# A change to a kernel

A Trainium2 kernel in Tile for eight cores. Each change is traced through the code before it is run; then its result is given, and at the end why.

## The inputs

From the reference program:

~~~python
D_MODEL = 2048
BATCH = 1
SEQ = 128
DEPTH = 1
DEC_BATCH = 1
DEC_SEQ = 512
PAST_LEN = 256
GRID_W = 64
N_HEADS_A = 8
HEAD_K = 128
HEAD_V = 128
WIDTH_A = N_HEADS_A * HEAD_V
N_GROUPS_B = 8
GROUP_C = 128
WIDTH_B = N_GROUPS_B * GROUP_C
MIX_WIDTH = WIDTH_A + WIDTH_B
SGU_CHUNK = 128
DELTA_CHUNK = 64
SHORT_CONV = 5
FFN_CONV = 3
D_FF = 5632
N_MOD = 6
EPS = 1e-6
QK_WIDTH = N_HEADS_A * HEAD_K
QKV_WIDTH = 2 * QK_WIDTH + WIDTH_A
IN_OFFSETS = (QKV_WIDTH, QKV_WIDTH + WIDTH_A, QKV_WIDTH + WIDTH_A + 2 * N_HEADS_A,
              QKV_WIDTH + WIDTH_A + 4 * N_HEADS_A, QKV_WIDTH + WIDTH_A + 4 * N_HEADS_A + WIDTH_B)
P_IN = QKV_WIDTH + WIDTH_A + 4 * N_HEADS_A + 2 * WIDTH_B
kernel_name = "hybrid_gdn_gmlp_flow_step"
_first_inputs = setup_float32
_narrow_inputs = setup_float32
~~~

The reference program's inputs, by name, type and shape, before any split over the cores:

~~~text
x_prompt: bfloat16 [1, 128, 2048]
x_sample: bfloat16 [1, 512, 2048]
state_fwd: bfloat16 [1, 1, 8, 128, 128]
state_bwd: bfloat16 [1, 1, 8, 128, 128]
c: bfloat16 [1, 2048]
c_ctx: bfloat16 [2048]
w_ada: bfloat16 [1, 2048, 12288]
b_ada: bfloat16 [1, 12288]
norm1_w: bfloat16 [1, 2048]
w_in: bfloat16 [1, 2048, 6176]
conv_a_w: bfloat16 [1, 1, 5, 3072]
a_log: bfloat16 [1, 2, 8]
dt_bias: bfloat16 [1, 2, 8]
gdn_norm_w: bfloat16 [1, 128]
sgu_norm_w: bfloat16 [1, 1024]
sgu_w: bfloat16 [1, 8, 128, 128]
sgu_b: bfloat16 [1, 8, 128]
w_out: bfloat16 [1, 2048, 2048]
norm2_w: bfloat16 [1, 2048]
w_up: bfloat16 [1, 2048, 11264]
ffn_conv_w: bfloat16 [1, 3, 3, 11264]
ffn_conv_b: bfloat16 [1, 11264]
w_down: bfloat16 [1, 5632, 2048]
final_norm_w: bfloat16 [2048]
~~~

## The kernel

This version passes the check below. Parts that the changes do not touch are left out, as marked.

~~~python
from collections import deque
import ml_dtypes
import numpy as np
import concourse.bass as bass
from concourse import mybir
F32 = mybir.dt.float32
BF = mybir.dt.bfloat16
A = mybir.AluOpType
AF = mybir.ActivationFunctionType
AX = mybir.AxisListType.X
SP = {mybir.EngineType.SP}
ALLC = ("core_a", "core_b", "hbm")
GROUPS = [list(range(8))]
D = 2048
KT = 16
EPS = 1e-6
FF = 704
LEVELS = (1, 2, 4, 8, 16, 32, 64)
def input_shard_spec():
    return {
        "c": (None, ALLC),
        "c_ctx": (ALLC,),
# ... lines 23 to 31 left out
        "norm2_w": (None, ALLC),
        "final_norm_w": (ALLC,),
    }
def _consts():
    n = np.arange(128)
    p, f = n[:, None], n[None, :]
    ident = (p == f).astype(np.float32)
    cum = np.stack([(p <= f), (p >= f)], 1).astype(np.float32)
    big = np.float32(1e30)
    neg = np.stack(
        [
            np.where(f >= p, 0, -big),
            np.where(f < p, 0, big),
            np.where(f <= p, 0, -big),
            np.where(f > p, 0, big),
        ],
        1,
    ).astype(np.float32)
    mk = []
    for m in LEVELS:
        full = (p // (2 * m) == f // (2 * m)) & ((p // m) % 2 == 0) & ((f // m) % 2 == 1)
        odd = full.reshape(128, 64 // m, 2, m)[:, :, 1].reshape(128, 64)
        fullb = (p // (2 * m) == f // (2 * m)) & ((p // m) % 2 == 1) & ((f // m) % 2 == 0)
        even = fullb.reshape(128, 64 // m, 2, m)[:, :, 0].reshape(128, 64)
        mk.append(np.stack([odd, even], 1) * -1.0)
    mk = np.stack(mk, 1).astype(np.float32)
    ca = np.concatenate([ident, np.ones((128, 128), np.float32)], 1)
    cb = np.concatenate([cum.reshape(128, -1), neg.reshape(128, -1), mk.reshape(128, -1)], 1)
    return ca.astype(ml_dtypes.bfloat16), cb.astype(ml_dtypes.bfloat16)
def kernel(tc, ins, outs):
    nc = tc.nc
    te, ve, se, po, sy = nc.tensor, nc.vector, nc.scalar, nc.gpsimd, nc.sync
    def exchange(out, src, stream=None, **pat):
        with tc.collective(replica_groups=GROUPS, shared_outs=[out], sems=1, stream=stream) as cc:
            (recv,) = cc.sems
            inc = cc.remote_dma_broadcast_einops(out, src, remote_sem=recv, **pat)
            cc.wait_inc(recv, inc, acquire=[out])
    def gather(out, src, pattern="R p f -> S p R f", stream=None):
        exchange(out, src, stream, repeat=pattern)
    def alltoall(out, src, pattern="R p S f -> S p R f", stream=None):
        exchange(out, src, stream, rearrange=pattern)
    pid = nc.partition_id()
    ca_np, cb_np = _consts()
    ca_d = nc.inline_tensor(ca_np, name="csta")
    cb_d = nc.inline_tensor(cb_np, name="cstb")
    per_cm = tc.sbuf_pool(name="per", bufs=1)
    per = per_cm.__enter__()
    bg_cm = tc.sbuf_pool(name="bg", bufs=1, side="right")
    bg = bg_cm.__enter__()
    ps_cm = tc.psum_pool(name="ps", bufs=4)
    psp = ps_cm.__enter__()
    def at(kb, shape, dt, name, bufs=1):
        return bg.tile(shape, dt, name=name, offset=int(kb * 1024), bufs=bufs)
    def bank(tag="f", dt=F32):
        return psp.tile([128, 512 if dt == F32 else 1024], dt, name="ps_" + tag, tag=tag)
    ca = per.tile([128, 256], BF, name="ca")
    sy.dma_start(out=ca[:], in_=ca_d[:, :])
    ident, ones = ca[:, 0:128], ca[:, 128:256]
    stA, stB, stC, stD = (per.tile([128, 128], BF, name="st" + n) for n in "ABCD")
    for st_ in (stB, stA, stD, stC):
        ve.memset(st_[:], 0.0)
    def rows(ap):
        return ap.rearrange("(a p) -> a p", p=128)
    se.dma_start(out=stB[0:2, :], in_=rows(ins["c_ctx"][:]))
    se.dma_start(out=stB[2:4, :], in_=rows(ins["c"][0, :]))
    se.dma_start(out=stA[0:96, :], in_=rows(ins["b_ada"][0, :]))
    se.dma_start(out=stA[96:112, :], in_=rows(ins["norm1_w"][0, :]))
    se.dma_start(out=stA[112:114, :], in_=rows(ins["norm2_w"][0, :]))
    se.dma_start(out=stA[114:116, :], in_=rows(ins["final_norm_w"][:]))
    ada_src = ins["w_ada"][0].rearrange("(k p) n -> p k n", p=128)
    w_in = ins["w_in"][0].rearrange("(t p) n -> p t n", p=128)
    ada1 = at(20, [128, 2, 4096], BF, "ada1")
    m1 = at(20, [128, 64], F32, "m1")
    xt = [at(36 + 4 * i, [128, D], BF, f"x{i}") for i in range(5)]
    wab = per.tile([128, KT, 32], BF, name="wab")
    NCB = 256 + 512 + 7 * 128
    cb = per.tile([128, NCB], BF, name="cb")
    cum = cb[:, 0:256].rearrange("p (d i) -> p d i", d=2)
    negm = cb[:, 256:768]
    zmask = cb[:, 768:NCB].rearrange("p (l i) -> p l i", l=7)
    adb = per.tile([128, 2, 2], BF, name="adb")
    wq = at(20, [128, 3, KT, 128], BF, "wq")
    wt = at(36, [128, 2, KT, 128], BF, "wt")
    wu = at(32, [128, KT, 128], BF, "wu")
    st0 = per.tile([128, 2, 128], BF, name="st0")
    sguw = per.tile([128, 128], BF, name="sguw")
    sgub = per.tile([1, 128], BF, name="sgub")
    snw = per.tile([128, 128], BF, name="snw")
    xo = per.tile([128, 5, 256], BF, name="xo")
    ada2 = [at(56 + 8 * q, [128, 2, 2048], BF, f"ada2_{q}") for q in range(4)]
    wo = at(100, [128, KT, 256], BF, "wo")
    def load_x(i):
        sy.dma_start(out=xt[i][:], in_=ins["x_prompt"][0] if i == 0 else ins["x_sample"][0, (i - 1) * 128 : i * 128, :])
    def load_w(dst, col):
        sy.dma_start(out=dst, in_=w_in[:, :, bass.ds(col + pid * 128, 128)])
    mhalf = per.tile([128, 1], F32, name="mhalf")
    po.memset(mhalf[:], -0.5)
    epst = per.tile([128, 1], F32, name="epst")
    po.memset(epst[:], EPS)
    def rsqrt(out, src):
        return po.tensor_tensor(out, src, mhalf[0 : out.shape[0], :].to_broadcast([out.shape[0], out.shape[-1]]), op=A.pow)
    def rsqrt_act(out, src, scale):
        return se.activation(out, src, AF.Abs_reciprocal_sqrt, scale=scale, bias=epst[0 : out.shape[0], :])
    with tc.manual_schedule(engines=SP):
        for i in range(4):
            load_x(i)
        for h in range(2):
            sy.dma_start(out=ada1[:, :, h * 2048 : h * 2048 + 2048], in_=ada_src[:, :, h * 2048 : h * 2048 + 2048])
        load_x(4)
    pB = bank("f", BF)
    te.transpose(pB[:, 0:128], stB[:], ident)
    csil = per.tile([128, 2, 2], BF, name="csil")
    se.activation(csil[:].rearrange("p k v -> p v k"), pB[:, 0:4].rearrange("p (v k) -> p v k", v=2), AF.Silu)
    pA = bank("f", BF)
    te.transpose(pA[:, 0:128], stA[:], ident)
    colA = per.tile([128, 128], F32, name="colA")
    mods = per.tile([128, 96, 2], F32, name="mods")
    def ada_mm(wtile, lo, n, pm):
        for t in range(n):
            for k in range(2):
                te.matmul(
                    pm[:, (lo + t) * 2 : (lo + t) * 2 + 2],
                    lhsT=wtile[:, k, t * 128 : (t + 1) * 128],
                    rhs=csil[:, k, :],
                    start=k == 0,
                    stop=k == 1,
                )
    def mod_sum(lo, n, rec):
        o = mods[:, lo : lo + n].rearrange("p t v -> p (t v)")
        ve.tensor_reduce(o, rec.rearrange("p r f -> p f r"), axis=AX, op=A.add)
        ve.tensor_tensor(
            mods[:, lo : lo + n],
            mods[:, lo : lo + n],
            colA[:, lo : lo + n].unsqueeze(2).to_broadcast([128, n, 2]),
            op=A.add,
        )
    ssx = per.tile([128, 6], F32, name="ssx")
    rsx = per.tile([128, 6], F32, name="rsx")
    hT = at(0, [128, KT, 640], BF, "hT")
    hflat = hT[:].rearrange("p k t -> p (k t)")
    def ss_act(i, a, b, c):
        se.activation(hflat[:, i * D + a : i * D + b], xt[i][:, a:b], AF.Square, accum_out=ssx[:, c : c + 1])
    def ss_dve(i, a, b, c):
        ve.scalar_tensor_tensor(
            hflat[:, i * D + a : i * D + b], xt[i][:, a:b], 1.0, xt[i][:, a:b], A.mult, A.mult, accum_out=ssx[:, c : c + 1]
        )
    def rstd_x(i):
        ve.tensor_scalar(rsx[:, i : i + 1], ssx[:, i : i + 1], 1.0 / D, EPS, A.mult, A.add)
        rsqrt(rsx[:, i : i + 1], rsx[:, i : i + 1])
    def scale_x(i):
        ve.tensor_scalar(xt[i][:], xt[i][:], rsx[:, i : i + 1], None, A.mult)
    first = per.tile([1, 1], BF, name="first")
    first_f = per.tile([1, 1], F32, name="first_f")
    a1 = per.tile([128, 16, 2], F32, name="a1")
    mr1 = at(88, [128, 8, 64], F32, "mr1")
    pm = bank("f")
    ada_mm(ada1, 0, 32, pm)
    with tc.manual_schedule(engines={mybir.EngineType.DVE, mybir.EngineType.Activation}):
        ve.tensor_copy(first[:], ca[0:1, bass.ds(pid, 1)])
        ss_act(0, 0, D, 0)
        ss_dve(1, 0, D, 1)
        rstd_x(0)
        scale_x(0)
        rstd_x(1)
        ve.tensor_copy(colA[:], pA[:, 0:128])
        ss_act(2, 0, D, 2)
        ss_dve(3, 0, D, 3)
        scale_x(1)
        rstd_x(2)
        rstd_x(3)
        scale_x(2)
        scale_x(3)
        ve.tensor_copy(m1[:], pm[:, 0:64])
        ss_act(4, 0, 1024, 4)
        ss_dve(4, 1024, D, 5)
        ve.tensor_tensor(ssx[:, 4:5], ssx[:, 4:5], ssx[:, 5:6], op=A.add)
        rstd_x(4)
        scale_x(4)
        gather(mr1[:], m1[:])
        mod_sum(0, 32, mr1[:])
        ve.scalar_tensor_tensor(
            a1[:], mods[:, 16:32], 1.0, colA[:, 96:112].unsqueeze(2).to_broadcast([128, 16, 2]), A.add, A.mult
        )
    with tc.manual_schedule(engines=SP):
        load_w(wq[:, 1], 1024)
        sy.dma_start(out=wab[:], in_=w_in[:, :, 4096:4128])
        sy.dma_start(out=cb[:], in_=cb_d[:, :])
        sy.dma_start(out=adb[:, 0, :], in_=ins["a_log"][0].rearrange("d h -> (d h)").partition_broadcast(128))
        sy.dma_start(out=adb[:, 1, :], in_=ins["dt_bias"][0].rearrange("d h -> (d h)").partition_broadcast(128))
        for q in (1, 0, 2):
            sy.dma_start(
                out=stD[5 * q : 5 * q + 5, :], in_=ins["conv_a_w"][0, 0, :, bass.ds(q * 1024 + pid * 128, 128)]
            )
        sy.dma_start(out=stD[15:16, :], in_=ins["gdn_norm_w"][:, :])
        load_w(wq[:, 0], 0)
        load_w(wq[:, 2], 2048)
        for q in range(4):
            sy.dma_start(out=ada2[q][:], in_=ada_src[:, :, 4096 + q * 2048 : 6144 + q * 2048])
        fcw = ins["ffn_conv_w"][0].rearrange("a b n -> (a b) n")
        for h in range(2):
            base = h * 5632
            for t in range(9):
                sy.dma_start(
                    out=stC[h * 45 + t * 5 : h * 45 + t * 5 + 5, :], in_=rows(fcw[t, bass.ds(base + pid * FF, 640)])
                )
            sy.dma_start(out=stC[90:99, h * 64 : h * 64 + 64], in_=fcw[:, bass.ds(base + 640 + pid * FF, 64)])
            sy.dma_start(
                out=stC[99 + 5 * h : 104 + 5 * h, :], in_=rows(ins["ffn_conv_b"][0, bass.ds(base + pid * FF, 640)])
            )
            sy.dma_start(
                out=stC[109:110, h * 64 : h * 64 + 64], in_=ins["ffn_conv_b"][:, bass.ds(base + 640 + pid * FF, 64)]
            )
        load_w(wt[:, 0], 4128 + 1024)
        sy.dma_start(out=snw[:], in_=ins["sgu_norm_w"][0].partition_broadcast(128))
        sy.dma_start(out=sguw[:], in_=ins["sgu_w"][0, 0])
        sy.dma_start(out=sgub[:], in_=ins["sgu_b"][0])
        load_w(wt[:, 1], 3072)
        load_w(wu[:], 4128)
        sy.dma_start(out=st0[:, 0, :], in_=ins["state_fwd"][0, 0, 0])
        sy.dma_start(out=st0[:, 1, :], in_=ins["state_bwd"][0, 0, 0])
        sy.dma_start(
            out=wo[:], in_=ins["w_out"][0].rearrange("(t p) n -> p t n", p=128)[:, :, bass.ds(pid * 256, 256)]
        )
        sy.dma_start(out=xo[:, 0, :], in_=ins["x_prompt"][0, :, bass.ds(pid * 256, 256)])
        sy.dma_start(
            out=xo[:, 1:5, :],
            in_=ins["x_sample"][0].rearrange("(c p) n -> p c n", p=128)[:, :, bass.ds(pid * 256, 256)],
        )
    for t in range(KT):
        pt = bank("fg"[t % 2], BF)
        for i in range(5):
            te.transpose(pt[:, i * 128 : (i + 1) * 128], xt[i][:, t * 128 : (t + 1) * 128], ident)
        for v, lo, hi in ((0, 0, 128), (1, 128, 640)):
            if t % 5 in (1, 3):
                se.activation(
                    hT[:, t, lo:hi], pt[:, lo:hi], AF.Identity, scale=a1[:, t, v : v + 1], bias=mods[:, t, v : v + 1]
                )
            else:
                ve.tensor_scalar(
                    hT[:, t, lo:hi], pt[:, lo:hi], a1[:, t, v : v + 1], mods[:, t, v : v + 1], A.mult, A.add
                )
    CH = (0, 1, 4, 2, 3)
    GR = ((0, 1), (1, 3), (3, 5))
    xpad = at(136, [128, 3, 648], BF, "xpad")
    po.memset(xpad[:, :, 0:2], 0.0)
    po.memset(xpad[:, :, 130:134], 0.0)
    po.memset(xpad[:, :, 646:648], 0.0)
    ZT = []
    for g, (lo, hi) in enumerate(GR):
        n = hi - lo
        zall = at(108 + 4 * lo, [128, 2048 * n], BF, f"zt{g}")
        po.memset(zall[:], 0.0)
        zz = []
        o = 0
        for m in LEVELS:
            w_ = 2 * n * (128 + m)
            zz.append(zall[:, o : o + w_].rearrange("p (q f) -> p q f", q=2 * n))
            o += w_
        ZT.append(zz)
    XX = at(47.5, [128, 5, 2, 256], BF, "XX")
    po.tensor_copy(
        XX[:].rearrange("p c d (s f) -> p (c d s) f", s=2), ident.unsqueeze(1).to_broadcast([128, 20, 128])
    )
    def small(name, dt=F32, shape=(128, 5, 2)):
        return per.tile(list(shape), dt, name=name)
    zm = per.tile([128, 7, 2, 128], BF, name="zm")
    wabs = per.tile([128, KT, 4], BF, name="wabs")
    abt = per.tile([128, 5, 4], F32, name="abt")
    spt, sneg, srel, glog, beta, ebe, lnb = (
        small(n) for n in ("spt", "sneg", "srel", "glog", "beta", "ebe", "lnb")
    )
    ealog = small("ealog", shape=(128, 2))
    ghl = small("ghl", BF, (128, 2, 5, 2))
    gc, ngc, kdx, egl, egc, beg = (small(n) for n in ("gc", "ngc", "kdx", "egl", "egc", "beg"))
    E = per.tile([128, 5, 4, 128], BF, name="E")
    colB = per.tile([128, 16], F32, name="colB")
    gnw = per.tile([128, 1], F32, name="gnw")
    dconv = at(139.875, [128, 15, 128], BF, "dconv")
    kq = at(146.5, [128, 5, 256], BF, "kq")
    kn = at(128, [128, 5, 128], BF, "kn")
    qn = at(129.25, [128, 5, 128], BF, "qn")
    vb = at(130.5, [128, 5, 2, 128], BF, "vb")
    kbg = at(133, [128, 5, 2, 128], BF, "kbg")
    kqT = at(52.5, [128, 5, 256], BF, "kqT")
    vv = at(151.5, [128, 5, 128], BF, "vv")
    ssq, rqk = small("ssq"), small("rqk")
    ja = per.tile([128, 128], BF, name="ja")
    jk = per.tile([128, 128], BF, name="jk")
    colC = per.tile([128, 110], F32, name="colC")
    i32 = per.tile([128, 32], BF, name="i32")
    m2 = per.tile([128, 128], F32, name="m2")
    mo = per.tile([128, 4, 2, 2], F32, name="mo")
    a2 = per.tile([128, 2, 2], F32, name="a2")
    sg = per.tile([128, 5, 128], BF, name="sg")
    gsv = at(149, [128, 5, 128], BF, "gsv")
    uT = at(150.25, [128, 640], BF, "uT")
    sst = per.tile([128, 5], F32, name="sst")
    rsv = per.tile([128, 5], F32, name="rsv")
    ssr = per.tile([128, 8, 5], F32, name="ssr")
    swT = per.tile([128, 128], BF, name="swT")
    obT = per.tile([128, 640], BF, name="obT")
    svn = at(152.75, [128, 5, 128], BF, "svn")
    idf = per.tile([128, 128], F32, name="idf")
    sso = per.tile([128, 5], F32, name="sso")
    rso = per.tile([128, 5], F32, name="rso")
    oaS = [per.tile([128, n], BF, name=f"oaS{q}") for q, n in enumerate((128, 256, 256))]
    og = per.tile([128, 5, 128], BF, name="og")
    Sb = per.tile([128, 2, 4, 128], BF, name="Sb")
    sto = per.tile([128, 2, 128], BF, name="sto")
    xoT = at(42.25, [128, 2, 640], BF, "xoT")
    nth = [0]
    def scratch():
        nth[0] += 1
        return at(44 + nth[0] % 3, [128, 256], F32, f"th{nth[0]}")
    def silu2(dst, src, n):
        for a in range(0, n, 256):
            b = min(n, a + 256)
            th = scratch()
            se.activation(th[:, 0 : b - a], src[:, a:b], AF.Tanh, scale=0.5)
            ve.scalar_tensor_tensor(dst[:, a:b], th[:, 0 : b - a], 1.0, src[:, a:b], A.add, A.mult)
    fills = deque()
    def fill(n):
        while n > 0 and fills:
            fills.popleft()()
            n -= 1
    def fill_project(w, evac_s, evac_p):
        box = {}
        def sample(k):
            if k == 0:
                box["s"] = bank("f")
            for kk in (k, k + 1):
                te.matmul(
                    box["s"][:], lhsT=w[:, kk, :], rhs=hT[:, kk, 128:640], start=kk == 0, stop=kk == KT - 1
                )
            if k == KT - 2:
                evac_s(box["s"][:])
        def prompt(k):
            if k == 0:
                box["p"] = bank("f")
            for kk in range(k, k + 8):
                te.matmul(
                    box["p"][:, 0:128], lhsT=w[:, kk, :], rhs=hT[:, kk, 0:128], start=kk == 0, stop=kk == KT - 1
                )
            if k == KT - 8:
                evac_p(box["p"][:, 0:128])
        p_ = [lambda k=k: prompt(k) for k in range(0, KT, 8)]
        s_ = [lambda k=k: sample(k) for k in range(0, KT, 2)]
        return p_, s_
    def fill_tokmajor(w, evac):
        box = {}
        def piece(i, k):
# ... lines 383 to 392 left out
            if k == 8 and i == 0:
                evac(slice(0, 1), p[:, 0:128])
        return [[lambda i=i, k=k: piece(i, k) for i in c for k in (0, 8)] for c in ((0,), (1, 2, 3, 4))]
    def conv_in(j):
        p_, s_ = fill_project(
            wq[:, j],
            lambda p: se.copy(xpad[:, j, 134:646], p),
            lambda p: ve.tensor_copy(xpad[:, j, 2:130], p),
        )
        fills.extend(p_ + s_)
    def conv5(dst, i, j):
        off = 0 if i == 0 else 132 + (i - 1) * 128
        for s in range(5):
            te.matmul(
                dst, lhsT=xpad[:, j, off + s : off + s + 128], rhs=dconv[:, j * 5 + s, :], start=s == 0, stop=s == 4
            )
    def cols(ap, m, par):
        return ap.rearrange("p (b t m) -> p b t m", t=2, m=m)[:, :, par, :]
    def cols2(ap, m, par):
        return ap.rearrange("p d (b t m) -> p d b t m", t=2, m=m)[:, :, :, par, :]
    def compact(ap, m):
        return ap.rearrange("p d (b m) -> p d b m", m=m)
    def ATt(i, d):
        return E[:, i, 2 * d, :]
    def XT(i, d):
        return XX[:, CH.index(i), d, (1 - d) * 128 : (1 - d) * 128 + 128]
    ET = mybir.EngineType
    ordered = tc.manual_schedule(engines={ET.PE, ET.DVE, ET.Activation, ET.Pool})
    ordered.__enter__()
    ve.tensor_copy(
        wabs[:], wab[:].rearrange("p k (q h) -> p k q h", h=8)[:, :, :, bass.ds(pid, 1)].rearrange("p k q h -> p k (q h)")
    )
    ve.tensor_copy(zm[:], zmask.unsqueeze(2).to_broadcast([128, 7, 2, 128]))
# ... lines 426 to 437 left out
    pB2 = bank("g", BF)
    te.transpose(pB2[:, 0:128], stD[:], ident)
    ve.tensor_copy(abt[:].rearrange("p c q -> p (c q)"), pab[:, 0:20])
    ve.tensor_tensor(spt[:], abt[:, :, 0:2], adb[:, 1, :].unsqueeze(1).to_broadcast([128, 5, 2]), op=A.add)
# ... lines 442 to 455 left out
    ve.tensor_tensor(
        dconv[:],
        ident.unsqueeze(1).to_broadcast([128, 15, 128]),
        colB[:, 0:15].unsqueeze(2).to_broadcast([128, 15, 128]),
        op=A.mult,
# ... lines 461 to 481 left out
    def conv_kq(c):
        i = CH[c]
        pc = bank("g")
        conv5(pc[:, 0:128], i, 0)
        conv5(pc[:, 128:256], i, 1)
        silu2(kq[:, i, :], pc, 256)
    def decays(c):
        i = CH[c]
        pE = bank("f")
        te.matmul(pE[:], lhsT=ident, rhs=negm, start=True, stop=False)
        for d in range(2):
            for h in range(2):
# ... lines 494 to 509 left out
    def norm_a(g):
        lo, hi = GR[g]
        for c in range(lo, hi):
            i = CH[c]
            se.activation(ja[:], kq[:, i, 0:128], AF.Square, accum_out=ssq[:, c, 0:1])
            ve.scalar_tensor_tensor(
                jk[:], kq[:, i, 128:256], 1.0, kq[:, i, 128:256], A.mult, A.mult, accum_out=ssq[:, c, 1:2]
            )
        rg = rqk[:, lo:hi].rearrange("p c a -> p (c a)")
        ve.tensor_scalar(rg, ssq[:, lo:hi].rearrange("p c a -> p (c a)"), 4.0 * EPS, None, A.add)
        return rsqrt(rg, rg)
    def norm_b(g):
        for c in range(*GR[g]):
            i = CH[c]
            ve.tensor_scalar(kn[:, i, :], kq[:, i, 128:256], rqk[:, c, 1:2], None, A.mult)
            ve.tensor_scalar(qn[:, i, :], kq[:, i, 0:128], rqk[:, c, 0:1], 128.0**-0.5, A.mult, A.mult)
            pT = bank("g", BF)
            te.transpose(pT[:, 0:128], qn[:, i, :], ident)
            te.transpose(pT[:, 128:256], kn[:, i, :], ident)
            se.copy(kqT[:, i, :], pT[:, 0:256])
    def norm_c(g):
        for c in range(*GR[g]):
            i = CH[c]
            pG = bank("g")
            te.matmul(pG[:, 0:256], lhsT=kqT[:, i, 128:256], rhs=kqT[:, i, :], start=True, stop=True)
            Ei = E[:, i].rearrange("p (d f) t -> p d (f t)", f=2)
            ve.tensor_tensor(Ei, pG[:, 0:256].unsqueeze(1).to_broadcast([128, 2, 256]), Ei, op=A.mult)
    def conv_v(cs):
        p = bank("f")
        for n, i in enumerate(cs):
            conv5(p[:, n * 128 : (n + 1) * 128], i, 2)
        silu2(vv[:, cs[0] : cs[-1] + 1].rearrange("p c e -> p (c e)"), p, 128 * len(cs))
    box2 = {}
    def ada_piece(q, h):
        if q == 0 and h == 0:
            box2["pm"] = bank("f")
        for t in range(8 * h, 8 * h + 8):
            for k in range(2):
                o = (q * 16 + t) * 2
                te.matmul(
                    box2["pm"][:, o : o + 2],
                    lhsT=ada2[q][:, k, t * 128 : (t + 1) * 128],
                    rhs=csil[:, k, :],
                    start=k == 0,
                    stop=k == 1,
                )
        if q == 3 and h == 1:
            ve.tensor_copy(m2[:], box2["pm"][:, 0:128])
    fills.extend([lambda q=q, h=h: ada_piece(q, h) for q in range(4) for h in range(2)])
    kdec = at(136, [128, 5, 2, 128], BF, "kdec")
    qdec = at(138.5, [128, 5, 2, 128], BF, "qdec")
    qdT = at(141, [128, 5, 2, 128], BF, "qdT")
    nwT = at(143.5, [128, 5, 2, 128], BF, "nwT")
    def kbgs(g):
        for c in range(*GR[g]):
            for d in range(2):
                i = CH[c]
                po.tensor_scalar(kbg[:, i, d, :], kn[:, i, :], beg[:, i, d : d + 1], 0.0, A.mult, A.add)
    wup = {}
    def operands(c):
        i = CH[c]
        for d in range(2):
            po.tensor_scalar(vb[:, i, d, :], vv[:, i, :], beta[:, i, d : d + 1], 0.0, A.mult, A.add)
            po.tensor_scalar(kdec[:, i, d, :], kn[:, i, :], kdx[:, i, d : d + 1], 0.0, A.mult, A.add)
            if i:
                po.tensor_scalar(qdec[:, i, d, :], qn[:, i, :], egc[:, i, d : d + 1], 0.0, A.mult, A.add)
    def modulation():
        box2["mr2"] = at(20, [128, 8, 128], F32, "mr2")
        gather(box2["mr2"][:], m2[:])
        wup_src = ins["w_up"][0].rearrange("(t p) n -> p t n", p=128)
        for j in (3, 0, 1, 2):
            w_ = wup[j] = at(56 + 11 * j, [128, 4, 1408], BF, f"wup{j}")
            for o, c, n in ((0, 0, FF), (768, 5632, 640), (FF, 6272, 64)):
                sy.dma_start(
                    out=w_[:, :, o : o + n], in_=wup_src[:, 4 * j : 4 * j + 4, bass.ds(c + pid * FF, n)]
                )
    def ffn_conv_cols():
        pC_ = bank("g", BF)
        te.transpose(pC_[:, 0:128], stC[:], ident)
        ve.tensor_copy(colC[:], pC_[:, 0:110])
        for q in range(4):
            ve.tensor_copy(i32[32 * q : 32 * q + 32, :], ident[32 * q : 32 * q + 32, 32 * q : 32 * q + 32])
    fills.append(modulation)
    conv_in(2)
    fills.extend([lambda: conv_v((0,)), lambda: conv_v((1, 2)), lambda: conv_v((3, 4))])
    def evac_g(sl, p):
        n = (sl.stop - sl.start) * 128
        silu2(sg[:, sl].rearrange("p c e -> p (c e)"), p, n)
    def evac_sv(sl, p):
        se.activation(gsv[:, sl].rearrange("p c e -> p (c e)"), p, AF.Gelu_apprx_tanh)
        for i in range(sl.start, sl.stop):
            se.activation(ja[:], gsv[:, i, :], AF.Square, accum_out=sst[:, i : i + 1])
    def after_sv():
        gather(ssr[:], sst[:], stream="s")
    for part_ in fill_tokmajor(wt[:, 0], evac_sv):
        fills.extend(part_)
    fills.append(after_sv)
    g_p, g_s = fill_tokmajor(wt[:, 1], evac_g)
    u_p, u_s = fill_project(
        wu,
        lambda p: se.activation(uT[:, 128:640], p, AF.Gelu_apprx_tanh),
        lambda p: se.activation(uT[:, 0:128], p, AF.Gelu_apprx_tanh),
    )
    fills.extend(g_p + u_p)
    fills.append(ffn_conv_cols)
    n_late = len(g_s + u_s)
    fills.extend(g_s + u_s)
    def merge_a(li, m, g):
        lo, hi = GR[g]
        nq = 2 * (hi - lo)
        z = ZT[g][li]
        p1 = bank("g")
        for c in range(lo, hi):
            for d in range(2):
                par = 1 - d
                q = 2 * (c - lo) + d
                te.matmul(
                    p1[:, q * 64 : q * 64 + 64],
                    lhsT=E[:, CH[c], 2 * d + 1, :],
                    rhs=cols(XX[:, c, d, par * 128 : par * 128 + 128], m, par),
                    start=True,
                    stop=True,
                )
        ve.tensor_tensor(
            cols2(z[:, :, m : m + 128], m, 0),
            compact(p1[:, 0 : nq * 64].rearrange("p (q t) -> p q t", t=64), m),
            compact(zm[:, li].rearrange("p c (d t) -> p (c d) t", d=2)[:, 0:nq], m),
            op=A.mult,
        )
        return p1
    def merge_b(li, m, g, p1):
        lo, hi = GR[g]
        nq = 2 * (hi - lo)
        z = ZT[g][li]
        last = m == 64
        for c in range(lo, hi):
            q = 2 * (c - lo)
            zf, zb = z[:, q, 0:128], z[:, q + 1, m : m + 128]
# ... lines 648 to 655 left out
        if last:
            for s, d in ((1, 0), (0, 1)):
                xv = XX[:, lo:hi, d, s * 192 : s * 192 + 64]
                ve.tensor_tensor(xv, xv, pv_[:, s, 0 : hi - lo, d, :], op=A.add)
            return
        XS = XX[:, lo:hi].rearrange("p c d (s f) -> p (c d) s f", s=2)
        for s in range(2):
# ... lines 663 to 669 left out
    def sgu_a():
        ve.tensor_reduce(rsv[:], ssr[:].rearrange("p r f -> p f r"), axis=AX, op=A.add)
        ve.tensor_scalar(rsv[:], rsv[:], 1.0 / 1024, EPS, A.mult, A.add)
        rsqrt(rsv[:], rsv[:])
        pw_ = bank("f", BF)
        te.transpose(pw_[:, 0:128], sguw[:], ident)
        ve.tensor_copy(swT[:], pw_[:, 0:128])
    def sgu_b(ch):
        pmx = bank("f")
        n = len(ch) * 128
        c0 = ch[0] * 128
        for q, i in enumerate(ch):
            ve.scalar_tensor_tensor(svn[:, i, :], gsv[:, i, :], rsv[:, i : i + 1], snw[:], A.mult, A.mult)
            o = pmx[:, q * 128 : q * 128 + 128]
            te.matmul(o, lhsT=svn[:, i, :], rhs=swT[:], start=True, stop=False)
            te.matmul(o, lhsT=ones[0:1, :], rhs=sgub[:], start=False, stop=True)
        ve.tensor_tensor(obT[:, c0 : c0 + n], pmx[:, 0:n], uT[:, c0 : c0 + n], op=A.mult)
# ... lines 687 to 689 left out
    SETS = ((0, 128, 0), (128, 256, 1), (384, 256, 1))
    def out_mm(chunks, lo):
        po_ = bank("g")
        for c, i in enumerate(chunks):
# ... lines 694 to 703 left out
            se.activation(ja[:], o, AF.Square, accum_out=sso[:, lo + c : lo + c + 1])
        return po_
    def out_gate(po_, chunks, lo):
        for c, i in enumerate(chunks):
            ve.scalar_tensor_tensor(
                og[:, lo + c, :], po_[:, c * 128 : (c + 1) * 128], rso[:, lo + c : lo + c + 1], sg[:, i, :], A.mult, A.mult
            )
    def out_a(chunks, lo):
        po_ = out_mm(chunks, lo)
        hi = lo + len(chunks)
        rsqrt_act(rso[:, lo:hi], sso[:, lo:hi], 1.0 / 128)
        out_gate(po_, chunks, lo)
    def out_b(chunks, lo, dst):
        pto = bank("g", BF)
        for c, i in enumerate(chunks):
            te.transpose(pto[:, c * 128 : (c + 1) * 128], og[:, lo + c, :], ident)
        ve.tensor_scalar(dst, pto[:, 0 : len(chunks) * 128], gnw[:], None, A.mult)
    stream = ("a", "b", "a")
    oaG = {}
    obg = {}
    xm = [per.tile([128, 2, n], BF, name=f"xm{q}") for q, n in enumerate((130, 256, 256))]
    rsB, h2, sqs, wbanks, ssgs = {}, {}, {}, {}, {}
    def ob_part(si):
        N = SETS[si][1]
        for t in range(2):
            pb = wbanks[si, t] = bank("f")
            for r in range(8):
                te.matmul(
                    pb[:, 0:N], lhsT=wo[:, 8 + r, t * 128 : (t + 1) * 128], rhs=obg[si][:, r], start=r == 0, stop=False
                )
    def oa_part(si):
# ... lines 735 to 738 left out
                te.matmul(
                    pb[:, 0:N], lhsT=wo[:, r, t * 128 : (t + 1) * 128], rhs=oaG[si][:, r, :], start=False, stop=r == 7
                )
            xc = x1[:, t, c0 : c0 + N]
            ve.scalar_tensor_tensor(xc, pb[:, 0:N], mo[:, 0, t, v : v + 1], xoT[:, t, c0 : c0 + N], A.mult, A.add)
            if t == 0:
                se.mul(xm[si][:, t, 0:N], xc, a2[:, t, v : v + 1])
            else:
                ve.tensor_scalar(xm[si][:, t, 0:N], xc, a2[:, t, v : v + 1], None, A.mult)
        M = N + 2 if si == 0 else N
        h2[si] = at((154, 116.25, 108)[si], [128, 8, 2, M], BF, f"h2_{si}")
        gather(
            h2[si][:].rearrange("p r t f -> p r (t f)"),
            xm[si][:].rearrange("p t f -> p (t f)"),
            stream=("b", "a", "b")[si],
        )
        sqs[si] = at((148.5, 146.5, 147.5)[si], [128, 2, N], BF, f"sq{si}")
        se.activation(sqs[si][:], x1[:, :, c0 : c0 + N], AF.Square)
    def rstd_gather(si):
        nt = SETS[si][1] // 128
        pss = bank("g")
        for c in range(nt):
            for t in range(2):
                te.matmul(
                    pss[:, c : c + 1],
                    lhsT=sqs[si][:, t, c * 128 : (c + 1) * 128],
                    rhs=ones[:, 0:1],
                    start=t == 0,
                    stop=t == 1,
                )
        ssl = per.tile([128, nt], F32, name=f"ssl{si}")
        se.copy(ssl[:], pss[:, 0:nt])
        ssgs[si] = per.tile([128, 8, nt], F32, name=f"ssg{si}")
        gather(ssgs[si][:], ssl[:], stream=("s", "s", None)[si])
    def rstd_bcast(si):
        nt = SETS[si][1] // 128
        rsl = per.tile([128, nt], F32, name=f"rsl{si}")
        ve.tensor_reduce(rsl[:], ssgs[si][:].rearrange("p r f -> p f r"), axis=AX, op=A.add)
        rsqrt_act(rsl[:], rsl[:], 1.0 / D)
        pbc = bank("g")
        for c in range(nt):
            te.matmul(
                pbc[:, c * 128 : (c + 1) * 128],
                lhsT=rsl[:, c : c + 1].to_broadcast([128, 128]),
                rhs=idf[:],
                start=True,
                stop=True,
            )
        rsB[si] = at((34.5, 52.5, 53.5)[si], [128, nt * 128], F32, f"rsB{si}")
        ve.tensor_copy(rsB[si][:], pbc[:, 0 : nt * 128])
    biasC = per.tile([128, 11, 2], F32, name="biasC")
    padsP = at(158.25, [128, 11, 130], BF, "padsP")
    pd = {}
    def pgrid(ct):
        return pd["s"][:, ct, :].rearrange("p (r f) -> p r f", r=10)
    ORDER = (4, 9, 10, 0, 1, 2, 3, 5, 6, 7, 8)
    cnt = [0]
    def wcols(k, ct):
        o = ct * 128 if ct < 5 else 640 if ct == 10 else 768 + (ct - 5) * 128
        return wup[k // 4][:, k % 4, o : o + 128]
    def up(si, ct):
        N = SETS[si][1]
        M = N + 2 if si == 0 else N
        ps_ = bank("f" if ct % 2 else "g")
        for k in range(KT):
            te.matmul(
                ps_[:, 0:M], lhsT=wcols(k, ct), rhs=h2[si][:, k // 2, k % 2, :], start=k == 0, stop=k == KT - 1
            )
        cnt[0] += 1
        if si == 0:
            ve.tensor_copy(biasC[:, ct, :], ps_[:, 128:130])
            ts = at(169.25 + 0.5 * (cnt[0] % 4), [128, 128], F32, f"ts{cnt[0]}")
        else:
            ts = at(100 + cnt[0] % 4, [128, 256], F32, f"ts{cnt[0]}")
        ins_ = ve.tensor_tensor(ts[:], ps_[:, 0:N], rsB[si][:], op=A.mult)
        if si == 0:
            se.activation(padsP[:, ct, 1:129], ts[:], AF.Identity, bias=biasC[:, ct, 0:1])
        else:
            se.activation(
                pgrid(ct)[:, 4 * si - 3 : 4 * si + 1, 1:65],
                ts[:].rearrange("p (r f) -> p r f", r=4),
                AF.Identity,
                bias=biasC[:, ct, 1:2],
            )
        return ins_.ins
    dgp = at(24, [128, 11, 9, 32], BF, "dgp")
    pfills = deque()
    def pfill(n):
        while n > 0 and pfills:
            pfills.popleft()()
            n -= 1
    def diag(ct):
        if ct < 10:
            w_ = colC[:, 0:90].rearrange("p (h t c) -> p h t c", h=2, c=5)[:, ct // 5, :, ct % 5]
        else:
            w_ = colC[:, 90:99]
        po.tensor_tensor(
            dgp[:, ct],
            i32[:].unsqueeze(1).to_broadcast([128, 9, 32]),
            w_.unsqueeze(2).to_broadcast([128, 9, 32]),
            op=A.mult,
        )
    pfills.extend([lambda ct=ct: diag(ct) for ct in range(11)])
    def bcol(blocks, name):
        b = per.tile([128, 4], F32, name=name)
        def row(i):
            for cg, ct in blocks[i]:
                po.tensor_copy(
                    b[32 * cg : 32 * cg + 32, i : i + 1], colC[32 * i : 32 * i + 32, 99 + ct : 100 + ct]
                )
        pfills.extend([lambda i=i: row(i) for i in range(4)])
        return b
    TAIL = (
        ((0, 4), (1, 10), (2, 9)),
        ((0, 4), (1, 10), (2, 9)),
        ((0, 4), (2, 9), (3, 10)),
        ((0, 4), (2, 9), (3, 10)),
    )
    GATE = tuple(tuple((j, j) for j in range(4)) for _ in range(4))
    VAL = tuple(tuple((j, 5 + j) for j in range(4)) for _ in range(4))
    bT, bG, bV = bcol(TAIL, "bT"), bcol(GATE, "bG"), bcol(VAL, "bV")
    po.memset(padsP[:, :, 0:1], 0.0)
    po.memset(padsP[:, :, 129:130], 0.0)
    held = deque()
    def slot(g, li, n=0):
        p1 = merge_a(li, LEVELS[li], g)
        flush()
        held.append((li, LEVELS[li], g, p1))
        fill(n)
    def flush():
        while held:
            merge_b(*held.popleft())
    conv_kq(0)
    norm_a(0)
    conv_kq(1)
    conv_kq(2)
    norm_a(1)
    conv_kq(3)
    conv_kq(4)
    norm_b(0)
    decays(0)
    norm_a(2)
    fill(1)
    norm_c(0)
    decays(1)
    norm_b(1)
    slot(0, 0, 1)
    decays(2)
    flush()
    fill(1)
    kbgs(1)
    norm_b(2)
    norm_c(1)
    slot(0, 1)
    decays(3)
    fill(1)
    flush()
    kbgs(2)
    decays(4)
    norm_c(2)
    slot(0, 2, 2)
    for n, (g, li) in enumerate(
        ((1, 0), (2, 0), (0, 3), (1, 1), (2, 1), (0, 4), (1, 2), (2, 2), (0, 5), (1, 3), (2, 3), (0, 6), (1, 4))
    ):
        slot(g, li, 2 if n < 3 else 3)
        if 5 <= n <= 9:
            operands(n - 5)
        if n == 10:
            own = bass.ds(pid * 2, 2)
            ve.tensor_reduce(
                mo[:].rearrange("p m t v -> p m (t v)"),
                box2["mr2"][:].rearrange("p r (m f) -> p m f r", m=4)[:, :, bass.ds(pid * 4, 4), :],
                axis=AX,
                op=A.add,
# ... lines 913 to 945 left out
    for i in CH[1:]:
        pQ = bank("g", BF)
        for d in range(2):
            te.transpose(pQ[:, d * 128 : d * 128 + 128], qdec[:, i, d, :], ident)
        se.copy(qdT[:, i].rearrange("p d t -> p (d t)"), pQ[:, 0:256])
    slot(1, 6, 2)
# ... lines 952 to 954 left out
    for t in range(2):
        px = bank("f", BF)
        for i in range(5):
            te.transpose(px[:, i * 128 : (i + 1) * 128], xo[:, i, t * 128 : (t + 1) * 128], ident)
        ve.tensor_copy(xoT[:, t, :], px[:, 0:640])
    ve.tensor_copy(idf[:], ident)
    for i in CH[1:]:
        pw = bank("g")
# ... lines 963 to 1023 left out
    pfill(4)
    for ct in ORDER[1:5]:
        up(0, ct)
    ob_part(1)
    oa_part(1)
# ... lines 1029 to 1035 left out
    pfill(99)
    for ct in ORDER[8:]:
        up(0, ct)
    ordered.__exit__(None, None, None)
    str_ = at(149, [128, 8, 256], BF, "str")
    gather(str_[:], sto[:].rearrange("p d e -> p (d e)"), stream="s")
    for d in range(2):
        sy.dma_start(out=outs[2 + d][0, 0].rearrange("h k e -> k h e"), in_=str_[:, :, d * 128 : d * 128 + 128])
    wdn = at(0, [128, 6, D], BF, "wdn")
    wd = ins["w_down"][0]
    def load_wdn(after):
        def load(k, p, n, row):
            x = sy.dma_start(out=wdn[p : p + n, k, :], in_=wd[row : row + n, :])
            tc.add_manual_dep(
                x.ins,
                after.name,
                mybir.DependencyInfo(mybir.DependencyClass.Sync, mybir.DependencyReason.DATA),
                reason="behind the exchanges",
            )
# ... lines 1055 to 1061 left out
    CS = ((0, 128), (128, 192), (320, 320))
    actT = at(45, [128, 6, 640], BF, "actT")
    def conv(blocks, si):
        pcs = [bank("f") for _ in range(4)]
        order = [(i, cg, ct) for i in range(4) for cg, ct in blocks[i]]
        r0, nr = ((1, 0), (0, 3), (3, 5))[si]
        for tap in range(9) if si else range(3, 6):
            dy, dx = tap // 3, tap % 3
            for i, cg, ct in order:
                r = slice(32 * i, 32 * i + 32)
                te.matmul(
                    pcs[i][32 * cg : 32 * cg + 32, 0 : CS[si][1]],
                    lhsT=dgp[r, ct, tap, :],
                    rhs=pgrid(ct)[r, r0 + dy : r0 + dy + nr, dx : dx + 64] if si else padsP[r, ct, dx : dx + 128],
                    start=tap == (0 if si else 3),
                    stop=tap == (8 if si else 5),
                    tile_position=(32 * i, 32 * cg),
                    skip_group_check=True,
                )
        return pcs
    gts = {}
    def conv_tail(si):
        c0, N = CS[si]
        pcs = conv(TAIL, si)
        base = (165.25, 116.25, 119.25)[si]
        u_ = N / 512
        gtl = at(base + 4 * u_, [128, 2, N], BF, f"gtl{si}")
        gt5 = [at(base + (6 + q) * u_, [128, N], BF, f"gt5{si}_{q}") for q in range(2)]
        c = slice(c0, c0 + N)
        for i in range(4):
# ... lines 1092 to 1108 left out
    def conv_gate(si):
        c0, N = CS[si]
        gts[si] = at((165.25, 116.25, 119.25)[si], [128, 4, N], BF, f"gts{si}")
        pcs = conv(GATE, si)
        for i in range(4):
            se.activation(gts[si][:, i, :], pcs[i][:, 0:N], AF.Silu, bias=bG[:, i : i + 1])
    def conv_val(si):
        c0, N = CS[si]
        pcs = conv(VAL, si)
        for i in range(4):
            ve.scalar_tensor_tensor(
                actT[:, i, c0 : c0 + N], pcs[i][:, 0:N], bV[:, i : i + 1], gts[si][:, i, :], A.add, A.mult
            )
    KORD = (4, 5, 0, 1, 2, 3)
    DOWN = (
# ... lines 1124 to 1153 left out
    def finish_a(g):
# ... lines 1155 to 1164 left out
        for t in range(2):
            pr = bank("fg"[t])
            for r in range(8):
                te.matmul(
                    pr[:, 0:N], lhsT=ident, rhs=rec[:, r, t * N : t * N + N], start=r == 0, stop=r == 7
                )
            ve.scalar_tensor_tensor(
# ... lines 1172 to 1177 left out
        for q, (o, n) in enumerate(tiles):
            py = bank("f", BF)
            for t in range(2):
                te.transpose(py[0:n, t * 128 : t * 128 + 128], xf[:, t, o : o + n], ident)
            for t in range(2):
                te.matmul(
# ... lines 1184 to 1190 left out
    def finish_b(g):
# ... lines 1192 to 1194 left out
        rsy = per.tile([128, nt], F32, name=f"rsy{g}")
# ... lines 1196 to 1198 left out
        for q, (o, n) in enumerate(tiles):
# ... lines 1200 to 1202 left out
            dst = outs[1][0, c0 + o - 128 : c0 + o - 128 + n, :] if c0 else outs[0][0]
            sy.dma_start(out=dst, in_=yo[0:n].rearrange("p r f -> p (r f)"))
    rstd_bcast(1)
    for n, ct in enumerate(ORDER):
        x_ = up(1, ct)
        if n == 0:
            load_wdn(x_)
# ... lines 1210 to 1215 left out
    rstd_bcast(2)
    for n, ct in enumerate(ORDER):
        up(2, ct)
        if n == 1:
            conv_tail(1)
# ... lines 1221 to 1250 left out
~~~

## The check

Each version is built for the chip and then run in the instruction-level simulator with its race detector on. The run must end, and the outputs must be finite and agree with the reference within bounds. A version can fail by a data race, a semaphore race, a deadlock, NaN or inf, wrong values, a read of memory that it has not written, or a refusal by the build. The simulator fills memory that was never written with NaN and refuses most reads of bytes that still belong to an earlier tile. Tile gives a tile its slot at its first write; tiles of one tag take their slots in the order in which the code first writes them, while other ready work may be reordered; a deadlock over slots is found when the kernel is built. The race detector takes semaphore waits and drains, with what follows from them, as order. Queue order serves between TensorE's matmuls and transposes, except in the row-tile case below; on another engine it does not order a compute instruction's write after an earlier compute instruction's read, whatever the distance. It also counts as data races, when nothing orders them, two engines on one PSUM bank and 32-partition quadrant, reads included; two matmuls from different row tiles of one tiling mode into one bank and quadrant; and two Pool instructions in which different Q7 cores both read or both write the same 16 partitions, the cores being counted from each operand's start partition. A wait on an engine's compute instruction covers its earlier compute instructions. Most reads of SBUF or PSUM bytes last written under another tensor's name are refused, padding included.

## Change 1, to the kernel above

~~~diff
--- before.py
+++ after.py
@@ -230,10 +230,10 @@
         fcw = ins["ffn_conv_w"][0].rearrange("a b n -> (a b) n")
         for h in range(2):
             base = h * 5632
-            for t in range(9):
-                sy.dma_start(
-                    out=stC[h * 45 + t * 5 : h * 45 + t * 5 + 5, :], in_=rows(fcw[t, bass.ds(base + pid * FF, 640)])
-                )
+            sy.dma_start(
+                out=stC[h * 45 : h * 45 + 45, :].rearrange("(t c) p -> t c p", c=5),
+                in_=fcw[:, bass.ds(base + pid * FF, 640)].rearrange("t (c p) -> t c p", p=128),
+            )
             sy.dma_start(out=stC[90:99, h * 64 : h * 64 + 64], in_=fcw[:, bass.ds(base + 640 + pid * FF, 64)])
             sy.dma_start(
                 out=stC[99 + 5 * h : 104 + 5 * h, :], in_=rows(ins["ffn_conv_b"][0, bass.ds(base + pid * FF, 640)])
~~~

### Trace

1. The diff has one hunk, in the SP `manual_schedule` block.
   - It removes nine `sy.dma_start` calls per `h`. Each wrote five rows of stC, `stC[h * 45 + t * 5 : h * 45 + t * 5 + 5, :]`, from one tap row of `fcw`.
   - It adds one `sy.dma_start` per `h`. Its destination is `stC[h * 45 : h * 45 + 45, :].rearrange("(t c) p -> t c p", c=5)` and its source is `fcw[:, bass.ds(base + pid * FF, 640)].rearrange("t (c p) -> t c p", p=128)`.
   - No pool tag, PSUM bank, explicit semaphore or new tile is involved. The tile stC is [128, 128] BF in `per`.

2. Is the source the same data? `fcw` is `rearrange("a b n -> (a b) n")`, so it has 9 rows. The slice takes 640 columns from `base + pid * FF`.
   - For h=0, pid=0, t=0 it covers columns 0 to 639, and c=0..4 takes 128 each. The old `rows(fcw[t, ...])` gave [5, 128] in the same order.
   - For t=4 and c=2 the source columns are base + pid*704 + 256 to 383 of tap 4, as before.
   - For h=1, pid=7, t=8 the slice starts at 5632 + 4928 = 10560 and ends at 11200, below 11264.
   - Splitting `(c p)` on the DRAM side is plain element stepping. Both sides have shape [9, 5, 128], so counts agree at 5760 elements, and both dtypes appear as before. The source closes.

3. Does the destination name the same rows logically? Flat row h*45 + 5t + c is wanted. For h=0 the first rows are t=0, c=0..4, rows 0 to 4. The middle trip, t=4, gives rows 20 to 24, and the last, t=8, gives rows 40 to 44. For h=1, t=8 gives rows 85 to 89. Row 90 starts the next DMA, `stC[90:99, ...]`, so nothing overlaps. Read as flat indices, the map is exact and each element is named once.

4. Is that destination a legal SBUF operand? Row 0 of the tile's pattern is partition 0, and stC rows are partitions. After `"(t c) p -> t c p"` the pattern is [5 rows, 9], [1 row, 5], [1 element, 128]. The leading dim steps five partitions. The second dim, c, is not leading and steps one whole partition. The Trainium skill's page on DMA (Bandwidth & Descriptors) names this very form, an SBUF-side pattern whose non-leading dim steps whole partitions. It says the DGE takes the partition from dim 0 only and applies later steps inside that partition's row, so data lands in unrelated bytes. It exempts only a destination walked through a DGE shape register. The dynamic index here, `bass.ds(base + pid * FF, 640)`, offsets the DRAM source; the stC destination is static. The exemption does not apply from the printed lines.

5. What follows if it is taken literally? A stC row is 128 × 2 = 256 bytes. For h=0, partitions 0, 5, ..., 40 receive c=0 correctly. The c=1..4 pieces go 256, 512, 768 and 1024 bytes further along the same partition, past the end of stC and into whatever follows it. Rows 1 to 4, 6 to 9 and so on keep the zeros of `ve.memset(st_[:], 0.0)`. Then `te.transpose(pC_[:, 0:128], stC[:], ident)` and `colC` carry zeros for channel tiles with c≥1, and `diag(ct)` builds zero taps in `dgp`. The convolution would be wrong, and neighbouring tiles would hold bytes written under the name stC.

6. Could the two outer dims collapse back? The step of t is 5 rows and c has count 5 with step 1 row, so the pair equals one [row, 45] dim on the destination. On the source the tap step is the full row of `fcw`, not 640, so t cannot merge with c there. A common three-dim shape [9, 5, 128] therefore keeps c separate. No printed line shows a re-merge of one side, which leaves a narrow path by which the pattern could still be harmless.

7. Do order and waits hold? The memset of stC precedes its DMAs through Tile's tracking, and the transpose in `ffn_conv_cols` reads the same tile after them. Nine completions become one per h, with Tile generating the waits. This place closes.

8. Descriptor count: 45 runs of 256 bytes per DMA, far below 65,535 per engine. That closes.

9. Weighing: the single fault is the destination operand, met on every schedule and before any run-time effect. A partition-stepping later dim is an operand the hardware rules do not admit, so a refusal at build is the likeliest first failure. Should it be let through, zero taps and overwritten neighbours come next. A pass remains possible only if the pattern is taken flat or re-merged into 45 consecutive partitions.

Verdict before the run: the build refuses it (chance of passing: 30 in 100).

### Result

The version read memory that it had not written, or went out of bounds.

~~~text
concourse.bass_interp.WorkerFailure: Worker process crashed during simulation: 2 (exit code 1), 3 (exit code 1), 5 (exit code 1), 6 (exit code 1), 7 (exit code 1), 8 (exit code 1)
Worker 2 raised ValueError: stC_114: access pattern [[640, 9], [1, 640]] at element offset 0, with 2-byte elements, spans bytes [0, 1280) of each partition, counted from the tensor's first byte there, but the tensor's bytes there are [0, 256). On trn2 a run past the end does not wrap into the next partition: it lands on whatever is allocated after the tensor in the same one. Keep the access inside the tensor, or allocate one tensor that covers the whole range
(The other workers' errors are in this exception's `raised`, and on stderr.)
~~~

## Trying a fix

Steps 4 and 5 found it. In the message, [640, 9] is the five-row step of t, and c and p fused into [1, 640]: 1280 bytes against stC_114's 256. Partitions must come from dim 0 alone, so the rows become c-major, with `diag` reading them so.

~~~diff
--- before.py
+++ after.py
@@ -231,8 +231,9 @@
         for h in range(2):
             base = h * 5632
-            sy.dma_start(
-                out=stC[h * 45 : h * 45 + 45, :].rearrange("(t c) p -> t c p", c=5),
-                in_=fcw[:, bass.ds(base + pid * FF, 640)].rearrange("t (c p) -> t c p", p=128),
-            )
+            for c in range(5):
+                sy.dma_start(
+                    out=stC[h * 45 + c * 9 : h * 45 + c * 9 + 9, :],
+                    in_=fcw[:, bass.ds(base + c * 128 + pid * FF, 128)],
+                )
             sy.dma_start(out=stC[90:99, h * 64 : h * 64 + 64], in_=fcw[:, bass.ds(base + 640 + pid * FF, 64)])
             sy.dma_start(
@@ -830,5 +831,5 @@
     def diag(ct):
         if ct < 10:
-            w_ = colC[:, 0:90].rearrange("p (h t c) -> p h t c", h=2, c=5)[:, ct // 5, :, ct % 5]
+            w_ = colC[:, 0:90].rearrange("p (h c t) -> p h c t", h=2, c=5)[:, ct // 5, ct % 5, :]
         else:
             w_ = colC[:, 90:99]
~~~

Each DMA now fills nine consecutive partitions, 256 bytes each, in the form already used for `stC[90:99, ...]`. Five transfers per h replace the original nine. Rows 0 to 89 are covered once, and column h*45 + c*9 + t of `colC` is what `diag` now picks. The remaining risk is a left-out reader of the old tap order, or a race exposed by the changed number and spread of the SP transfers. Chance of passing: 90 in 100.

The patched version passed the check.

The pass confirms the nine-row destinations together with the new `diag` reading; neither hunk was run alone, and the patched version was not run on a chip. The patch cures the fault and adds no wait. It gives up the change's single transfer per `h` and keeps a smaller saving: five instead of the kernel's nine. The pass also bears out that no left-out reader needed the old tap order. No other printed place shows the slip.

## Why change 1 failed

Only dim 0 of an SBUF access moves partitions, save for a DMA destination walked through a DGE shape register, and a run past the row's end does not wrap. The Trainium skill's DMA page states both, and the message repeats the second. Before the change, each of the nine DMAs per `h` stepped one row in dim 0 and stayed inside it. On a chip the overrun would land on whatever is allocated after stC, and rows 1 to 4 of each five would likely stay zero.

The trace in hindsight. Steps 4 and 5 found the fault, and the offsets of step 5 already gave the reach. Step 9 went wrong: it took an operand "the hardware rules do not admit" for a build refusal. The row that step 4 paraphrased says that such a pattern "Builds and runs but mis-addresses".

Step 6's conclusion is also false. It tested only whether t and c merge, and concluded that c stays separate. It never tried c with p, which are contiguous on both sides, so each side collapses to 9 × 640. That merge leaves a run longer than stC's 128-element row, so it does not make the pattern harmless. Step 8's 45 runs of 256 bytes are then 9 runs of 1280 bytes; its conclusion stands.

To carry over. When several SBUF DMAs are folded into one by splitting the partition dim in a `rearrange`, write out the merged [step, count] pairs and compare the later dims' extent with the tensor's bytes per partition. An overrun can pass the build: the simulator then refuses it, while a chip would run on with the data at wrong addresses.
